# A change to a kernel

A Trainium2 kernel in raw Bass. Each change is traced through the code before it is run; then its result is given, and at the end why.

## The inputs

From the reference program:

~~~python
D_MODEL = 1024
BATCH = 1
SEQ = 2048
DEPTH = 1
CHUNK = 64
SSD_EXPAND = 2
SSD_INNER = SSD_EXPAND * D_MODEL
SSD_HEADDIM = 64
SSD_HEADS = SSD_INNER // SSD_HEADDIM
SSD_GROUPS = 4
SSD_STATE = 128
SSD_CONV = 4
SSD_CONV_DIM = SSD_INNER + 2 * SSD_GROUPS * SSD_STATE
DT_MIN = 0.001
DT_MAX = 0.1
SC_WIDTH = D_MODEL
SC_CONV = 3
N_BRANCHES = 2
_S0 = SSD_INNER
_S1 = _S0 + SSD_CONV_DIM
_S2 = _S1 + SSD_HEADS
_S3 = _S2 + SC_WIDTH
_S4 = _S3 + SC_WIDTH
_S5 = _S4 + SC_WIDTH
IN_DIM = _S5 + N_BRANCHES * D_MODEL
IN_SPLITS = (_S0, _S1, _S2, _S3, _S4, _S5)
N_EXPERTS = 32
TOP_K = 4
EXPERT_FF = D_MODEL
SWIGLU_LIMIT = 7.0
SWIGLU_ALPHA = 1.702
DN_ALPHA = (2.0 * DEPTH) ** 0.25
DN_BETA = (8.0 * DEPTH) ** -0.25
LN_EPS = 1e-5
RMS_EPS = 1e-5
N_ADA = 6
kernel_name = 'hybrid_ssd_shortconv_moe_deepnorm'
_drawn_inputs = setup_inputs
def setup_inputs(seed: int = 0) -> dict:
    key = jax.random.key(seed)
    ks = jax.random.split(key, 26)
    L, D = DEPTH, D_MODEL
    def nrm(k, shape, scale):
        return jax.random.normal(k, shape, jnp.float32) * scale
    dt0 = jnp.exp(jax.random.uniform(ks[7], (L, SSD_HEADS), jnp.float32,
                                     minval=math.log(DT_MIN), maxval=math.log(DT_MAX)))
    return {
        'x': nrm(ks[0], (BATCH, SEQ, D), 1.0),
        'c': nrm(ks[1], (BATCH, D), 1.0),
        'w_ada': nrm(ks[2], (L, D, N_ADA * D), D ** -0.5),
        'b_ada': nrm(ks[3], (L, N_ADA * D), 0.02),
        'w_in': nrm(ks[4], (L, D, IN_DIM), D ** -0.5),
        'conv_ssd_w': nrm(ks[5], (L, SSD_CONV, SSD_CONV_DIM), SSD_CONV ** -0.5),
        'conv_ssd_b': nrm(ks[6], (L, SSD_CONV_DIM), 0.02),
        'dt_bias': dt0 + jnp.log(-jnp.expm1(-dt0)),
        'a_log': jnp.log(jax.random.uniform(ks[8], (L, SSD_HEADS), jnp.float32, minval=1.0, maxval=16.0)),
        'd_skip': 1.0 + nrm(ks[9], (L, SSD_HEADS), 0.02),
        'ssd_norm_w': 1.0 + nrm(ks[10], (L, SSD_INNER), 0.02),
        'w_ssd_out': nrm(ks[11], (L, SSD_INNER, D), DN_BETA * SSD_INNER ** -0.5),
        'conv_short_w': nrm(ks[12], (L, SC_CONV, SC_WIDTH), SC_CONV ** -0.5),
        'w_short_out': nrm(ks[13], (L, SC_WIDTH, D), DN_BETA * SC_WIDTH ** -0.5),
        'b_gate': nrm(ks[14], (L, N_BRANCHES * D), 0.02),
        'w_o': nrm(ks[15], (L, D, D), DN_BETA * D ** -0.5),
        'ln1_g': 1.0 + nrm(ks[16], (L, D), 0.02),
        'ln1_b': nrm(ks[17], (L, D), 0.02),
        'w_router': nrm(ks[18], (L, D, N_EXPERTS), D ** -0.5),
        'b_router': nrm(ks[19], (L, N_EXPERTS), 0.01),
        'w_gu': nrm(ks[20], (L, N_EXPERTS, D, 2 * EXPERT_FF), D ** -0.5),
        'b_gu': nrm(ks[21], (L, N_EXPERTS, 2 * EXPERT_FF), 0.02),
        'w_down': nrm(ks[22], (L, N_EXPERTS, EXPERT_FF, D), DN_BETA * EXPERT_FF ** -0.5),
        'b_down': nrm(ks[23], (L, N_EXPERTS, D), 0.02),
        'ln2_g': 1.0 + nrm(ks[24], (L, D), 0.02),
        'ln2_b': nrm(ks[25], (L, D), 0.02),
    }
def setup_inputs(seed=0):
    import zlib
    import numpy as np
    out = dict(_drawn_inputs(seed))
    spreads = {}
    factors = {'conv_ssd_b': 8.0,
     'd_skip': 25.625,
     'ssd_norm_w': 24.592,
     'b_gate': 8.0,
     'b_router': 4.356,
     'b_gu': 8.0,
     'b_down': 8.0,
     'ln2_g': 8.285,
     'ln2_b': 8.033}
    for name, (base, spread) in spreads.items():
        noise = np.random.default_rng([zlib.crc32(name.encode()), seed]).standard_normal(out[name].shape)
        drawn = base * np.exp(spread * noise) if base else spread * noise
        out[name] = __import__('jax').numpy.asarray(drawn.astype(out[name].dtype))
    for name, factor in factors.items():
        out[name] = (out[name] * factor).astype(out[name].dtype)
    return out
~~~

## The kernel

This version passes the check below. Parts that the changes do not touch are left out, as marked.

~~~python
import math
from contextlib import ExitStack
import concourse.bass as bass
from concourse import mybir
F32 = mybir.dt.float32
F32R = mybir.dt.float32r
I32 = mybir.dt.int32
F16 = mybir.dt.float16
U32 = mybir.dt.uint32
ALU = mybir.AluOpType
ACT = mybir.ActivationFunctionType
AX = mybir.AxisListType
P = 128
D = 1024
SEQ = 2048
KD = D // P
TT = SEQ // P
INNER = 2 * D
HEADS = 32
HD = 64
# ... lines 21 to 23 left out
CONV = 4
SCONV = 3
EXPERTS = 32
TOPK = 4
FF = D
# ... lines 29 to 31 left out
DN_ALPHA = 2.0 ** 0.25
EPS = 1e-5
BANK = 512
# ... lines 35 to 45 left out
MOE_TILES = SEQ * TOPK // P + EXPERTS
# ... lines 47 to 50 left out
ADA_G1, ADA_SH2, ADA_SC2, ADA_G2 = range(4)
# ... lines 52 to 55 left out
def wait(eng, sem, value):
    if isinstance(value, int) and value <= 0:
        return
    eng.wait_ge(sem, value)
def apart(eng, S):
    eng.sem_inc(S.passed, 1)
# ... lines 62 to 85 left out
        self.eng, self.sem, self.n, self.k = eng, sem, 0, 0
# ... lines 87 to 95 left out
    def sb(name, shape, dt=F32):
        return ctx.enter_context(nc.sbuf_tensor(f"{phase}_{name}", shape, dt))
# ... lines 98 to 106 left out
class Rows:
    GROUP = 4
    W = GROUP * BANK
# ... lines 110 to 113 left out
        sb, ps = stack(ctx, nc, "mod")
# ... lines 115 to 126 left out
    def store(self, pool, S, g):
        pool.wait_ge(self.row_added, g)
        for j in range(self.GROUP):
            b = (g - 1) * self.GROUP + j
            apart(pool, S)
            pool.dma_start(S.ada_d[0:1, b * BANK:(b + 1) * BANK], self.strip(self.bias[g - 1], j)).then_inc(self.row_out, 16)
        pool.wait_ge(self.row_out, 16 * self.GROUP * g)
def steps_of(pe, M, h_hi, h_lo, cols, ks=range(KD)):
# ... lines 135 to 140 left out
def project_bank(pe, S, w_hi, w_lo, h_hi, h_lo, b, ks=range(KD)):
    cols = slice(b * BANK, (b + 1) * BANK)
# ... lines 143 to 146 left out
def front(nc, A, S, sem, sems, M, h_hi, h_lo):
    with ExitStack() as ctx:
        sb, ps = stack(ctx, nc, "nin")
        R = 4
        GROUP = 4
        W = GROUP * BANK
# ... lines 153 to 163 left out
        mv = [sb(f"mv{i}", [P, 2]) for i in range(R)]
        sd = [sb(f"sd{i}", [P, 1]) for i in range(R)]
        rs = [sb(f"rs{i}", [P, 1]) for i in range(R)]
# ... lines 167 to 169 left out
        KH = KD // 2
        psT = [ps(f"t{i}", [P, KH, P]) for i in range(2)]
        psC = S.psP0[:, 3 * BANK:3 * BANK + BANK // P * GROUP].rearrange("p (m j) -> p m j", j=GROUP)
        x_in = sems("nin_x", R)
        small_in, col_in, consts, silu_done, first_kept, turned, biased, table, bias_in, bias_zero, plus_one, dt_rounded, dt_split = (
# ... lines 175 to 177 left out
        halves, stats, sqrt_done, inverse, normed, transposed, modulated, rounded, split = (
            sem(f"nin_{n}") for n in ("halves", "stats", "sqrt", "inverse", "normed", "transposed", "modulated", "rounded", "split"))
        def chunks_with(t):
            return range(PARTS + 2 * t, PARTS + 2 * t + 2)
        with nc.Block() as block:
# ... lines 183 to 308 left out
            def _(act):
                def root(t):
# ... lines 311 to 347 left out
            def _(dve):
# ... lines 349 to 363 left out
                def low(t):
                    dve.wait_ge(rounded, t + 1)
                    cols = slice(t * P, (t + 1) * P)
# ... lines 367 to 379 left out
                shift, scale = slice(SH1, SH1 + KD), slice(SC1, SC1 + KD)
# ... lines 381 to 401 left out
def decay(nc, A, S, sem, sems, M, h_hi, h_lo):
    with ExitStack() as ctx:
        sb, ps = stack(ctx, nc, "dec")
        W = TT * HEADS
# ... lines 406 to 412 left out
        zero = sb("zero", [P, W])
# ... lines 414 to 419 left out
        dt_done, link, exp_a, exp_v, ln_u, la_ready, sums, turned, copied, tail = (
# ... lines 421 to 497 left out
        sb, _ = stack(ctx, nc, "prj")
# ... lines 499 to 520 left out
        S.yo, S.late = S.kept("y", [P, 2, BANK]), S.kept("late", [P, 3, BANK])
        scan_tiles(nc, A, S, sem, sems, h_hi, h_lo, w_hi, w_lo, gb, w_split, done, load_w, round_w, split_w)
def whole_tiles(nc, A, S, sem, sems, h_hi, h_lo, w_hi, w_lo, gb, params, w_split, done, load_w, round_w, split_w):
    with ExitStack() as ctx:
        sb, ps = stack(ctx, nc, "prj")
# ... lines 526 to 533 left out
        stored = sems("prj_stored", 2)
        filled, act_out, act_part, drained, link = (
            sem("prj_filled"), sem("prj_act_out"), sem("prj_act_part"), sem("prj_drained"), sem("prj_link"))
        zero = sb("zero", [P, D])
# ... lines 538 to 556 left out
        with nc.Block() as block:
# ... lines 558 to 599 left out
            def _(act):
# ... lines 601 to 606 left out
                def xbc(n, i, s):
                    ahead(n, s)
                    wait(act, stored[s], 8 * (ROW_XBC + i - s))
                    act.activation(ob[s][:], psP[s][:], ACT.Identity, bias=cb[:, bass.ds(i, 1)],
                                   scale=cw[:, bass.ds(i * CONV + CONV - 1, 1)]).then_inc(act_part, 1)
                    act.wait_ge(drained, n + 1)
                    act.activation(ob[s][:], ob[s][:], ACT.Silu).then_inc(act_out, 1)
                def z(n, i, s):
                    ahead(n, s)
                    act.wait_ge(stored[s], 8 * (Z_STORED + i - s))
                    if isinstance(i, int) and i == N_Z - 1:
                        for b in range(TB):
                            cols = slice(b * BANK, (b + 1) * BANK)
# ... lines 620 to 689 left out
            def _(pool):
                def store(m, s):
                    apart(pool, S)
                    pool.dma_start(S.rows_d[bass.ds(m * P, P), :], ob[s][:]).then_inc(stored[s], 16)
                def xbc(n, i, s):
                    pool.wait_ge(act_out, n + 1)
                    store(ROW_XBC + i, s)
                def z(n, i, s):
                    if isinstance(i, int) and i == N_Z - 1:
                        return
                    pool.wait_ge(act_out, n + (1 - 2 * N_SC))
                    store(ROW_Z + i, s)
                def short(n, i, s, part):
                    if part == 1:
                        pool.wait_ge(link, i * SCONV + (N_XBC * (CONV - 2) + SCONV))
# ... lines 705 to 714 stand in the diff
        GT = HG * HD // P
        UNITS = GROUPS * TT
        TB = SEQ // BANK
# ... lines 718 to 734 left out
        yo = [S.yo[:, i, :].rearrange("p (a t) -> p a t", a=GT) for i in range(2)]
# ... lines 736 to 739 left out
        psB = ps("b", [P, BANK])
# ... lines 741 to 772 left out
        with nc.Block() as block:
            @block.sync
            def _(sp):
                def load_x(u):
                    g, c = place(u)
                    s, cols = u % 2, slice(c * P, (c + 1) * P)
# ... lines 779 to 827 left out
            def _(pe):
# ... lines 829 to 854 left out
                def back(u):
# ... lines 856 to 862 left out
                    for h in range(HG):
                        rows, cols = slice(h % 2 * HD, (h % 2 + 1) * HD), slice(h // 2 * P, (h // 2 + 1) * P)
# ... lines 865 to 887 left out
            def _(act):
# ... lines 889 to 910 left out
                def keep_gate(B):
                    if not is_q(B):
# ... lines 913 to 915 left out
                        gate = n // 3 * 2 + n % 3
# ... lines 917 to 1011 left out
def branches(nc, A, S, sem, sems):
    with ExitStack() as ctx:
        sb, ps = stack(ctx, nc, "brn")
# ... lines 1015 to 1031 left out
        ta, stored = S.ta, S.mixin_out
# ... lines 1033 to 1035 left out
        psB = [ps(f"b{i}", [P, BANK]) for i in range(2)]
# ... lines 1037 to 1039 left out
        nw_in, rounded, low, summed, w_rounded, w_split, item_used, unit_done, ss_done, root_done, rstd_ready, part_a, \
            part_b, scaled, combined, gates_on = (sem(f"brn_{n}") for n in (
# ... lines 1042 to 1050 left out
        with nc.Block() as block:
# ... lines 1052 to 1112 left out
            def _(pool):
                def store(u, n, s, tb):
                    pool.wait_ge(combined, u + 1)
                    apart(pool, S)
                    pool.dma_start(S.mixin_d[bass.ds(n * P, P), tb * BANK:(tb + 1) * BANK], ta[s][:]).then_inc(stored[s], 16)
# ... lines 1118 to 1249 left out
def mix_out(nc, A, S, sem, sems):
    with ExitStack() as ctx:
        sb, ps = stack(ctx, nc, "mix")
        wo_hi = sb("wo_hi", [P, KD, D], F32R)
        wo_lo = sb("wo_lo", [P, KD, D], F32R)
        lg = sb("ln_g", [P, D])
        lb = sb("ln_b", [P, D])
# ... lines 1257 to 1259 left out
        def pair(name, shape, dt=F32):
            return [sb(f"{name}{i}", shape, dt) for i in range(2)]
        mt, mt_hi, mt_lo = S.m, pair("m_hi", [P, KD, P], F32R), pair("m_lo", [P, KD, P], F32R)
        R = 4
        C = 4
        def ring(name, shape, dt=F32):
            return [sb(f"{name}{i}", shape, dt) for i in range(R)]
# ... lines 1267 to 1272 stand in the diff
        psM = [ps(f"m{i}", [P, D]) for i in range(2)]
        KH = KD // 2
        psT = [ps(f"t{i}", [P, KH, P]) for i in range(2)]
        psL = ps("logits", [P, BANK])
        psR = ps("rank", [P, TT * EXPERTS])
        iota_e = sb("iota_e", [P, EXPERTS])
        idx, idxf = sb("idx", [P, 8], U32), sb("idxf", [P, TOPK])
        strict, ones = sb("strict", [P, P], F16), sb("ones", [P, P], F16)
        past = [sb(f"past{i}", [P, EXPERTS], F16) for i in range(C)]
# ... lines 1282 to 1288 stand in the diff
        CHOICE = 6
        m_rounded, m_split, mixed, gated, summed, halves, stats, root1, inv1, centred1, x1_ready, halves2, stats2, \
            root2, inv2, centred2, h_ready, turned, h_kept, routed, logits = (sem(f"mix_{n}") for n in (
                "m_rounded", "m_split", "mixed", "gated", "summed", "halves", "stats", "root1", "inv1", "centred1",
                "x1", "halves2", "stats2", "root2", "inv2", "centred2", "h", "turned", "h_kept", "routed", "logits"))
        with nc.Block() as block:
            @block.sync
            def _(sp):
# ... lines 1297 to 1318 left out
                for t in range(2, TT):
                    if t == TT - BANK // P:
                        for part in S.mixin_out:
                            sp.wait_ge(part, 16 * (D // P * SEQ // BANK // 2 - 1))
# ... lines 1323 to 1328 left out
            def _(pool):
                pool.iota(iota_e[:], [[1, EXPERTS]], base=0, channel_multiplier=0, allow_small_or_imprecise_dtypes=True).then_inc(made, 1)
                pool.memset(ones[:], 1.0).then_inc(made, 1)
                pool.memset(past[0][:], 0.0).then_inc(made, 1)
                pool.wait_ge(made, 3)
                pool.affine_select(out=strict[:], in_=ones[:], pattern=[[1, P]], compare_op=ALU.is_gt, fill=0.0,
# ... lines 1335 to 1350 stand in the diff
                def round_m(t):
                    act.wait_ge(t_in[t % 2], 16 * (t // 2 + 1))
                    wait(act, mixed, 2 * (t - 1))
                    act.copy(mt_hi[t % 2][:], mt[t % 2][:]).then_inc(m_rounded, 1)
                def first_root(t):
                    act.wait_ge(stats, t + 1)
                    act.activation(sd[t % R][:], mv[t % R][:, 1:2], ACT.Sqrt, bias=S.eps[:]).then_inc(root1, 1)
# ... lines 1358 to 1363 stand in the diff
                        act.wait_ge(turned, 2 * t + half + 1)
                        act.copy(hT[t % 2][:, half * KH:(half + 1) * KH, :], psT[half][:]).then_inc(h_kept, 1)
                round_m(0)
                for k in range(KD):
                    act.wait_ge(wo_in[k % NWO], 16 * (k // NWO + 1))
                    act.copy(wo_hi[:, k, :], wo[k % NWO][:]).then_inc(wo_rounded, 1)
                for t in range(TT + 2):
# ... lines 1371 to 1373 left out
                        first_root(t - 1)
                    if t >= 2:
# ... lines 1376 to 1381 stand in the diff
                    s, cols = t % 2, slice(half * BANK, (half + 1) * BANK)
                    for n, (x, w) in enumerate(((mt_hi, wo_hi), (mt_hi, wo_lo), (mt_lo, wo_hi))):
                        last = pe.matmul(psM[s][:, cols], x[s][:, k, :], w[:, k, cols], start=(k == 0 and n == 0),
# ... lines 1385 to 1416 left out
                def rank(q):
                    cols = slice(q * EXPERTS, (q + 1) * EXPERTS)
# ... lines 1419 to 1424 left out
                def count():
# ... lines 1426 to 1445 left out
            def _(dve):
# ... lines 1447 to 1449 left out
                def residual(t):
# ... lines 1451 to 1455 left out
                    for part in range(parts):
                        cols = slice(part * D // parts, (part + 1) * D // parts)
# ... lines 1458 to 1462 left out
                def first_moments(t):
                    s = t % R
                    for half in range(2):
                        dve.wait_ge(summed, t + 1 + (half if t == TT - 1 else 0))
                        dve.bn_stats(st[s][:, half, :], r[:, half * BANK:(half + 1) * BANK]).then_inc(halves, 1)
                def first_centre(t):
                    s = t % R
                    dve.wait_ge(halves, 2 * (t + 1))
                    apart(dve, S)
                    dve.bn_aggr(mv[s][:], st[s][:]).then_inc(stats, 1)
                    dve.wait_ge(stats, t + 1)
                    dve.scalar_tensor_tensor(out=r[:], in0=r[:], scalar=mv[s][:, 0:1], in1=lg[:], op0=ALU.subtract,
                                             op1=ALU.mult).then_inc(centred1, 1)
                def first_scale(t):
                    s = t % R
                    dve.wait_ge(root1, t + 1)
# ... lines 1479 to 1485 stand in the diff
                    s = t % R
                    dve.wait_ge(x1_ready, t + 1)
                    for half in range(2):
                        dve.bn_stats(st2[s][:, half, :], x1[s][:, half * BANK:(half + 1) * BANK]).then_inc(halves2, 1)
                def second_centre(t):
# ... lines 1491 to 1495 left out
                    wait(dve, h_out[s], 16 * (t // R))
                    wait(dve, turned, 2 * (t - R + 1))
# ... lines 1498 to 1586 left out
def route(nc, A, S, sem, sems):
    with ExitStack() as ctx:
        sb, ps = stack(ctx, nc, "rt")
# ... lines 1590 to 1621 left out
        iotas, link, negated, exped, dense_ready, owned, owners, tabled, flagged, rowed, token_picks, listed = (
# ... lines 1623 to 1625 left out
        with nc.Block() as block:
            @block.gpsimd
            def _(pool):
# ... lines 1629 to 1632 left out
                pool.iota(spare[:], [[1, 1]], base=SEQ, channel_multiplier=1, allow_small_or_imprecise_dtypes=True).then_inc(iotas, 1)
            @block.tensor
            def _(pe):
                pe.wait_ge(owned, 1)
                pe.matmul(psE[:, 0:P], te_wide[:], S.ident[:], start=True, stop=True).then_inc(owners, 1)
                for j in range(J):
                    pe.wait_ge(token_picks, j // TOPK + 1)
                    pe.wait_ge(rowed, j // (J // G) + 1)
                    last = pe.matmul(psK[:, 0:MOE_COLS], pick_row[:, j, :], pick_col[:, j, :], start=j == 0, stop=j == J - 1)
# ... lines 1642 to 1647 stand in the diff
                for c, dst in enumerate(S.w_gu):
                    sp.dma_start(dst[:], A["w_gu_t"][bass.ds(own * GU_ROWS + c * P, P), :]).then_inc(S.gu_in[c], 16)
                sp.wait_ge(dense_ready, 1)
                apart(sp, S)
                sp.dma_start(S.dense_d.rearrange("(t p e) o -> p t (e o)", p=P, e=E),
                             S.dense[:].rearrange("p (t e) -> p t e", e=E)).then_inc(S.dense_out, 16)
            @block.scalar
            def _(act):
                act.wait_ge(negated, 1)
                for t in range(TT):
                    act.activation(grown[:, t, :], S.logits[:, t * E:(t + 1) * E], ACT.Exp, bias=least[:, t:t + 1]).then_inc(exped, 1)
# ... lines 1659 to 1664 left out
            def _(dve):
# ... lines 1666 to 1716 left out
                W = J // G
# ... lines 1718 to 1750 left out
def experts(nc, A, S, sem, sems):
    with ExitStack() as ctx:
        sb, ps = stack(ctx, nc, "moe")
        F2 = 2 * FF
        KF = FF // P
# ... lines 1756 to 1760 left out
        w_gu = S.w_gu
        w_dn = [sb(f"w_dn{k}", [P, CHUNK * U]) for k in range(DL)]
        b_gu, xs, rows, home_i = S.b_gu, S.xs, S.rows, S.home_i
# ... lines 1764 to 1777 stand in the diff
                sem(f"moe_{n}") for n in (
                    "bgu_in", "picked", "gu_hi", "gu_lo", "dn_hi", "dn_lo", "gu_used",
                    "dn_used", "h_turned", "h_hi", "h_lo", "g_added", "u_added", "u_cut", "gated",
                    "sig", "act", "a_turned", "a_hi", "a_lo", "rows_kept"))
        LEAD = 6
        AHEAD = 3
        def tiles(eng, step):
            count = eng.value_load(S.tiles[0:1, 0:1], min_val=SEQ * TOPK // P, max_val=MOE_TILES)
            def at(r, lag, fn, *more):
                if isinstance(r, int) and r < lag:
# ... lines 1788 to 1799 left out
        with nc.Block() as block:
            @block.gpsimd
            def _(pool):
                def fetch_tokens(i):
# ... lines 1804 to 1808 left out
                    pool.indirect_dma_start(xs[:], None, S.h2_d, bass.IndirectOffsetOnAxis(ap=tok_i[:], axis=0)).then_inc(x_in, 16)
                def store(i):
# ... lines 1811 to 1818 stand in the diff
                def fetch_prob(i):
                    wait(pool, rows_kept, i)
                    wait(pool, prob_in, 16 * i)
                    if isinstance(i, int) and i == 0:
                        pool.wait_ge(S.dense_out, 16)
# ... lines 1824 to 1827 left out
                    pool.indirect_dma_start(prob[:], None, S.dense_d, bass.IndirectOffsetOnAxis(ap=prob_i[:], axis=0)).then_inc(prob_in, 16)
                def step(at):
                    at(4, store)
                    at(3, fetch_prob)
                    at(0, fetch_tokens)
                count = tiles(pool, step)
# ... lines 1834 to 1955 left out
            def _(dve):
# ... lines 1957 to 1961 left out
                def gu_ahead(i):
                    if isinstance(i, int) and i == 0:
                        for n in range(AHEAD):
                            gu_unit(i, n)
                def gu_unit(i, n):
                    dve.wait_ge(gu_hi, GU * i + n + 1)
                    dve.tensor_tensor(w_lo[n % NB][:], raw(w_gu, n), w_hi[n % NB][:].bitcast(F32), ALU.subtract).then_inc(gu_lo, 1)
                def dn(i, units):
                    for n in units:
                        b = (GU + n) % NB
                        dve.wait_ge(dn_hi, DN * i + n + 1)
                        dve.tensor_tensor(w_lo[b][:], raw(w_dn, n), w_hi[b][:].bitcast(F32), ALU.subtract).then_inc(dn_lo, 1)
# ... lines 1974 to 1979 stand in the diff
                    dve.tensor_tensor(up[:], psG[:, FF:F2], b_gu[:, FF:F2], ALU.add).then_inc(u_added, 1)
                def gate_up(i):
                    dve.wait_ge(u_added, i + 1)
                    dve.tensor_scalar(up[:], up[:], LIMIT + 1.0, 1.0 - LIMIT, ALU.min, ALU.max).then_inc(u_cut, 1)
                    dve.wait_ge(u_cut, i + 1)
                    dve.wait_ge(g_added, i + 1)
                    dve.scalar_tensor_tensor(out=up[:], in0=gate[:], scalar=LIMIT, in1=up[:], op0=ALU.min, op1=ALU.mult).then_inc(gated, 1)
                def activate(i):
                    dve.wait_ge(sig_done, i + 1)
                    dve.wait_ge(gated, i + 1)
                    dve.scalar_tensor_tensor(out=up[:], in0=gate[:], scalar=SIG_AT_LIMIT, in1=up[:], op0=ALU.min, op1=ALU.mult).then_inc(act_ready, 1)
# ... lines 1991 to 2014 left out
            def _(sp):
# ... lines 2016 to 2037 left out
                def fetch_bias_gu(i):
                    fetch(i, [(b_gu, lambda e: S.b_gu_d[bass.ds(e, 1), :].to_broadcast([P, F2]), bgu_in, u_added, i)])
# ... lines 2040 to 2043 left out
                count = tiles(sp, step)
                for landed, past in ((gu_in, 16), (dn_in, 0), ([bgu_in], 16)):
                    for part in landed:
                        sp.wait_ge(part, 16 * count + past)
# ... lines 2048 to 2129 stand in the diff
                    for c in range(D // BANK):
                        cols = slice(c * BANK, (c + 1) * BANK)
                        pe.matmul(psB[t % B][:, cols], d_part[:, t * P:(t + 1) * P], b_part[:, cols], start=False, stop=True).then_inc(added, 1)
            @block.scalar
            def _(act):
# ... lines 2135 to 2163 stand in the diff
                        dve.bn_stats(st[s][:, half, :], psB[t % B][:, half * BANK:(half + 1) * BANK]).then_inc(halves, 1)
# ... lines 2165 to 2198 stand in the diff
        def sem(name):
            in_use.append(nc.alloc_semaphore(name=name))
            return in_use[-1]
# ... lines 2202 to 2205 left out
        def sems(name, n):
            return [sem(f"{name}{i}") for i in range(n)]
        def dram(name, shape, dt=F32):
            return nc.dram_tensor(name, shape, dt).ap()
        S = Shared()
        S.passed = nc.alloc_semaphore(name="passed")
        S.ada_d = dram("ada_scratch", (1, 4 * D))
        S.rows_d = dram("rows_scratch", (N_ROWS * P, SEQ))
# ... lines 2214 to 2220 stand in the diff
        S.dense_d = dram("dense_scratch", (SEQ * EXPERTS, 1))
        sb, _ = stack(top, nc, "keep")
        S.ident = sb("ident", [P, P])
        S.tri = sb("tri", [P, P])
        S.ones = sb("ones", [P, P])
        S.eps = sb("eps", [P, 1])
        S.bank_stores, S.y_stores = N_LATE * SEQ // BANK // 3, GROUPS * TT // 2
        S.y_out, S.bank_out, S.brn_w_in = ([nc.alloc_semaphore(name=f"{name}{i}") for i in range(n)]
                                           for name, n in (("y_out", 2), ("bank_out", 3), ("brn_w", 3)))
# ... lines 2230 to 2233 left out
        S.prj_w = kept("w0", [P, KD, P])
        S.brn_w, S.w0 = [S.prj_w], []
# ... lines 2236 to 2238 left out
        S.w_hi0, S.w_lo0 = S.w0
        with ExitStack() as ctx:
# ... lines 2241 to 2247 left out
            with ExitStack() as hctx:
# ... lines 2249 to 2256 left out
                S.psP0 = ps("p0", [P, SEQ])
                first_sbuf = hctx.enter_context(ExitStack())
                S.heads = first_sbuf.enter_context(nc.sbuf_tensor("first_heads", [HEADS, SEQ], F32, side="right"))
# ... lines 2260 to 2263 left out
                with ExitStack() as dctx:
                    M = Rows(dctx, nc, S, sem)
                    front(nc, A, S, sem, sems, M, h_hi, h_lo)
                    decay(nc, A, S, sem, sems, M, h_hi, h_lo)
# ... lines 2268 to 2276 stand in the diff
        S.expert = sb("expert", [P, MOE_COLS], I32)
        S.fresh = sb("fresh", [P, MOE_COLS], I32)
        S.tiles = sb("tiles", [P, 3], I32)
        with ExitStack() as mctx:
            sb, _ = stack(mctx, nc, "mix")
            S.wo, S.m = [sb(f"wo{i}", [P, D]) for i in range(4)], [sb(f"m{i}", [P, KD, P]) for i in range(2)]
            S.ta, S.mixin_out = [sb(f"out{i}", [P, BANK]) for i in range(2)], sems("brn_stored", 2)
            S.last_out = sem("brn_last_stored")
            S.wo_in, S.m_in = sems("mix_wo", 4), sems("mix_in", 2)
            in_use.extend(S.y_out + S.bank_out + S.brn_w_in)
            branches(nc, A, S, sem, sems)
# ... lines 2288 to 2293 stand in the diff
        S.spent = in_use[:]
# ... lines 2295 to 2304 stand in the diff
        combine(nc, A, S, sem, sems, out)
        in_use.append(S.passed)
        release_semaphores()
def layouts(i):
# ... lines 2309 to 2318 left out
    def col_tiles(w, width=P):
        rows, n = w.shape
# ... lines 2321 to 2358 left out
    arrays, A = {}, {}
# ... lines 2360 to 2362 left out
        A[name] = nc.dram_tensor(f"in_{name}", a.shape, mybir.dt.from_np(a.dtype), kind="ExternalInput").ap()
# ... lines 2364 to 2367 left out
~~~

## The check

Each version is built for the chip and then run in the instruction-level simulator with its race detector on. The run must end, and the outputs must be finite and agree with the reference within bounds. A version can fail by a data race, a semaphore race, a deadlock, NaN or inf, wrong values, a read of memory that it has not written, or a refusal by the build. The simulator fills memory that was never written with NaN and refuses most reads of bytes that still belong to an earlier tile. The race detector takes semaphore waits and drains, with what follows from them, as order. Queue order serves between TensorE's matmuls and transposes, except in the row-tile case below; on another engine it does not order a compute instruction's write after an earlier compute instruction's read, whatever the distance. It also counts as data races, when nothing orders them, two engines on one PSUM bank and 32-partition quadrant, reads included; two matmuls from different row tiles of one tiling mode into one bank and quadrant; and two Pool instructions in which different Q7 cores both read or both write the same 16 partitions, the cores being counted from each operand's start partition. A wait on an engine's compute instruction covers its earlier compute instructions. Most reads of SBUF or PSUM bytes last written under another tensor's name are refused, padding included.

## Change 1, to the kernel above

~~~diff
--- before.py
+++ after.py
@@ -705,10 +705,9 @@
                         store(ROW_Q + i, s)
                 pool.memset(zero[:], 0.0).then_inc(zeroed, 1)
                 pool.wait_ge(zeroed, 1)
-                for t in range(TT + 1):
-                    pool.dma_start(S.sum_d[t * P:(t + 1) * P, :], zero[:]).then_inc(filled, 16)
+                pool.dma_start(S.sum_d[SEQ:SEQ + P, :], zero[:]).then_inc(filled, 16)
                 kinds(pool, xbc, z, short)
-                pool.wait_ge(filled, 16 * (TT + 1))
+                pool.wait_ge(filled, 16)
 def scan_tiles(nc, A, S, sem, sems, h_hi, h_lo, w_hi, w_lo, gb, w_split, done, load_w, round_w, split_w):
     with ExitStack() as ctx:
         sb, ps = stack(ctx, nc, "ssd")
@@ -1267,6 +1266,7 @@
         wr = sb("w_router", [P, KD, EXPERTS])
         br = sb("b_router", [P, EXPERTS])
         xt, r, x1, xn = ring("x", [P, D]), sb("r", [P, D]), ring("x1", [P, D]), ring("xn", [P, D])
+        ax = pair("ax", [P, D])
         st, mv, sd, rs = ring("st", [P, 2, 6]), ring("mv", [P, 2]), ring("sd", [P, 1]), ring("rs", [P, 1])
         st2, mv2, sd2, rs2 = ring("st2", [P, 2, 6]), ring("mv2", [P, 2]), ring("sd2", [P, 1]), ring("rs2", [P, 1])
         hT = [wo[i][:].rearrange("p (k t) -> p k t", k=KD) for i in range(2)]
@@ -1282,7 +1282,8 @@
         ranks = sb("ranks", [P, TOPK, EXPERTS])
         par_in, wo_rounded, wo_split = (sem(f"mix_{n}") for n in ("params", "wo_rounded", "wo_split"))
         wo_in, t_in = S.wo_in, S.m_in
-        x1_out, h_out = sems("mix_x1_out", R), sems("mix_h_out", R)
+        ax_out, h_out = sems("mix_ax_out", 2), sems("mix_h_out", R)
+        x1_scaled = sem("mix_x1_scaled")
         x_in = sems("mix_x_in", R)
         made, choice, ranked, weighed, rank_kept, counted = (sem(f"mix_{n}") for n in (
             "made", "choice", "ranked", "weighed", "rank_kept", "counted"))
@@ -1335,16 +1336,17 @@
                                    base=0, channel_multiplier=-1).then_inc(made, 1)
                 def store(t):
                     s = t % R
-                    pool.wait_ge(x1_ready, t + 1)
+                    pool.wait_ge(x1_scaled, t + 1)
                     apart(pool, S)
-                    pool.dma_start(S.x1_d[t * P:(t + 1) * P, :], x1[s][:]).then_inc(x1_out[s], 16)
+                    pool.dma_start(S.sum_d[t * P:(t + 1) * P, :], ax[t % 2][:]).then_inc(ax_out[t % 2], 16)
                     pool.wait_ge(h_ready, t + 1)
                     apart(pool, S)
                     pool.dma_start(S.h2_d[t * P:(t + 1) * P, :], xn[s][:]).then_inc(h_out[s], 16)
                 for t in range(TT):
                     store(t)
+                for s in range(2):
+                    pool.wait_ge(ax_out[s], 16 * TT // 2)
                 for s in range(R):
-                    pool.wait_ge(x1_out[s], 16 * TT // R)
                     pool.wait_ge(h_out[s], 16 * TT // R)
             @block.scalar
             def _(act):
@@ -1358,6 +1360,10 @@
                 def second_root(t):
                     act.wait_ge(stats2, t + 1)
                     act.activation(sd2[t % R][:], mv2[t % R][:, 1:2], ACT.Sqrt, bias=S.eps[:]).then_inc(root2, 1)
+                def scale_x1(t):
+                    act.wait_ge(x1_ready, t + 1)
+                    wait(act, ax_out[t % 2], 16 * (t // 2))
+                    act.activation(ax[t % 2][:], x1[t % R][:], ACT.Identity, scale=DN_ALPHA).then_inc(x1_scaled, 1)
                 def keep_h(t):
                     wait(act, routed, t - 1)
                     for half in range(2):
@@ -1376,6 +1382,7 @@
                         keep_h(t - 2)
                     if 1 <= t <= TT:
                         second_root(t - 1)
+                        scale_x1(t - 1)
             @block.tensor
             def _(pe):
                 def mix_step(t, half, k):
@@ -1479,7 +1486,7 @@
                     dve.reciprocal(rs[s][:], sd[s][:]).then_inc(inv1, 1)
                     dve.wait_ge(inv1, t + 1)
                     dve.wait_ge(centred1, t + 1)
-                    wait(dve, x1_out[s], 16 * (t // R))
+                    wait(dve, x1_scaled, t - R + 1)
                     dve.scalar_tensor_tensor(out=x1[s][:], in0=r[:], scalar=rs[s][:], in1=lb[:], op0=ALU.mult,
                                              op1=ALU.add).then_inc(x1_ready, 1)
                 def second_moments(t):
@@ -1642,6 +1649,7 @@
                 last.then_inc(listed, 1)
             @block.sync
             def _(sp):
+                sp.dma_start(S.g2[:], S.ada_d[0, ADA_G2 * D:(ADA_G2 + 1) * D].partition_broadcast(P)).then_inc(S.g2_in, 16)
                 sp.wait_ge(tabled, 1)
                 apart(sp, S)
                 own = sp.value_load(S.expert[0:1, 0:1], min_val=0, max_val=E - 1)
@@ -1764,14 +1772,14 @@
         w_hi, w_lo = ([sb(f"{n}{i}", [P, U], F32R) for i in range(NB)] for n in ("w_hi", "w_lo"))
         hT_hi, hT_lo = sb("hT_hi", [P, KD, P], F32R), sb("hT_lo", [P, KD, P], F32R)
         aT_hi, aT_lo = sb("aT_hi", [P, KF, P], F32R), sb("aT_lo", [P, KF, P], F32R)
-        gate, up = sb("gate", [P, FF]), sb("up", [P, FF])
         tok_i = sb("tok_i", [P, 1], I32)
         psG = ps("gu", [P, F2])
         psD = ps("down", [P, D])
         psT = ps("t", [P, KD, P])
         prob_i, prob = sb("prob_i", [P, 1], I32), sb("prob", [P, 1])
+        gate, up = sb("gate", [P, FF]), sb("up", [P, FF])
         prob_at, prob_in = sem("moe_prob_at"), sem("moe_prob")
-        x_in, stored, homed = sem("moe_x"), S.stored, sem("moe_homed")
+        x_in, stored, homed, rows_gated = sem("moe_x"), S.stored, sem("moe_homed"), sem("moe_rows_gated")
         gu_in, dn_in = S.gu_in, sems("moe_dn_in", DL)
         bgu_in, picked, gu_hi, gu_lo, dn_hi, dn_lo, gu_used, dn_used, h_turned, \
             h_hi, h_lo, g_added, u_added, u_cut, gated, sig_done, act_ready, a_turned, a_hi, a_lo, rows_kept = (
@@ -1811,8 +1819,12 @@
                     wait(pool, stored, 16 * i)
                     apart(pool, S)
                     pool.tensor_copy(home_i[:], S.slot_home[:, bass.ds(i, 1)]).then_inc(homed, 1)
+                    if isinstance(i, int) and i == 0:
+                        pool.wait_ge(S.g2_in, 16)
+                    pool.wait_ge(rows_kept, i + 1)
+                    pool.tensor_tensor(rows[:], rows[:], S.g2[:], ALU.mult).then_inc(rows_gated, 1)
                     pool.wait_ge(homed, i + 1)
-                    pool.wait_ge(rows_kept, i + 1)
+                    pool.wait_ge(rows_gated, i + 1)
                     apart(pool, S)
                     pool.indirect_dma_start(S.sum_d, bass.IndirectOffsetOnAxis(ap=home_i[:], axis=0), rows[:], None,
                                             compute_op=ALU.add).then_inc(stored, 16)
@@ -1974,6 +1986,8 @@
                 def add_bias(i):
                     dve.wait_ge(gu_used, GU * (i + 1))
                     dve.wait_ge(bgu_in, 16 * (i + 1))
+                    if isinstance(i, int) and i == 0:
+                        dve.wait_ge(S.dense_out, 16)
                     wait(dve, act_ready, i)
                     dve.tensor_tensor(gate[:], psG[:, 0:FF], b_gu[:, 0:FF], ALU.add).then_inc(g_added, 1)
                     wait(dve, a_turned, i)
@@ -2048,82 +2062,85 @@
                         apart(sp, S)
                 sp.wait_ge(gu_lo, GU * count)
                 apart(sp, S)
-                for t in range(TT):
-                    sp.dma_start(S.rows_of(t), S.x1_d[t * P:(t + 1) * P, :]).then_inc(S.x1_in[t // 4], 16)
-                sp.wait_ge(u_added, count)
+                sp.wait_ge(S.dense_out, 16)
                 apart(sp, S)
-                sp.dma_start(b_gu[:, 0:D], S.ada_d[0, ADA_G2 * D:(ADA_G2 + 1) * D].partition_broadcast(P)).then_inc(S.last_in, 16)
-                sp.dma_start(b_gu[:, D:F2], A["ln2_g"][0].partition_broadcast(P)).then_inc(S.last_in, 16)
-                sp.wait_ge(x_in, 16 * count + 32)
-                apart(sp, S)
-                sp.dma_start(xs[:], A["ln2_b"][0].partition_broadcast(P)).then_inc(S.last_in, 16)
+                for i in range(3):
+                    sp.dma_start(S.dense3[:, :, i, :], S.dense_d.rearrange("(t p e) o -> p t (e o)", p=P, e=EXPERTS)).then_inc(S.dense_in, 16)
+                for i in range(3):
+                    sp.dma_start(S.b_dn[i * EXPERTS:(i + 1) * EXPERTS, :], A["b_down"]).then_inc(S.bdn_in, 16)
+                sp.dma_start(S.last_g, A["ln2_g"][0].partition_broadcast(P)).then_inc(S.last_in, 16)
+                sp.dma_start(S.last_b, A["ln2_b"][0].partition_broadcast(P)).then_inc(S.last_in, 16)
 def combine(nc, A, S, sem, sems, out):
     with ExitStack() as ctx:
         sb, ps = stack(ctx, nc, "fin")
         R = 6
         Y = 4
         B = 4
+        LAST = TT - 1
         def ring(name, n, shape, dt=F32):
             return [sb(f"{name}{i}", shape, dt) for i in range(n)]
         acc, yo = ring("acc", R, [P, D]), ring("y", Y, [P, D])
         st, mv, sd, rs = (ring(n, Y, w) for n, w in (("st", [P, 2, 6]), ("mv", [P, 2]), ("sd", [P, 1]), ("rs", [P, 1])))
-        g2, lg, lb = S.b_gu[:, 0:D], S.b_gu[:, D:2 * D], S.xs[:]
+        g2, lg, lb, b_dn = S.g2, S.last_g, S.last_b, S.b_dn
         E3 = 3 * EXPERTS
-        b_dn = sb("b_dn", [E3, D])
         b_part = sb("b_part", [E3, D], F32R)
         b_high = sb("b_high", [E3, D], F32R)
-        dense3 = sb("dense3", [P, TT, 3, EXPERTS])
         d_part = sb("d_part", [E3, SEQ], F32R)
         d_high = sb("d_high", [E3, SEQ], F32R)
-        alpha = sb("alpha", [P, P])
         sums = ps("sums", [P, B * D])
         psT = sums[0:E3, 2 * D:2 * D + SEQ]
         psB = [sums[:, i * D:(i + 1) * D] for i in range(B)]
-        bdn_in, alpha_ready, bdn_gated, copied, bdn_high, bdn_ready, turned, dense_high, dense_ready, taken, gated, added, \
-            halves, stats, root, inverse, centred, ready = (sem(f"fin_{n}") for n in (
-                "b_dn", "alpha", "b_dn_gated", "copied", "b_dn_high", "b_dn_ready", "turned", "dense_high", "dense_ready",
-                "taken", "gated", "added", "halves", "stats", "root", "inverse", "centred", "ready"))
+        bdn_gated, bdn_high, bdn_ready, turned, dense_high, dense_ready, taken, added, \
+            halves, stats, root, inverse, centred, scaled, ready = (sem(f"fin_{n}") for n in (
+                "b_dn_gated", "b_dn_high", "b_dn_ready", "turned", "dense_high", "dense_ready",
+                "taken", "added", "halves", "stats", "root", "inverse", "centred", "scaled", "ready"))
         row_in, stored = sems("fin_rows", R), sems("fin_stored", Y)
         with nc.Block() as block:
             @block.gpsimd
             def _(pool):
-                pool.wait_ge(S.last_in, 48)
-                for t in range(TT):
-                    pool.wait_ge(row_in[t % R], 16 * (t // R + 1))
-                    pool.tensor_tensor(acc[t % R][:], acc[t % R][:], g2, ALU.mult).then_inc(gated, 1)
+                pool.wait_ge(S.last_in, 32)
+                for t in range(LAST):
+                    pool.wait_ge(scaled, t + 1)
+                    pool.tensor_tensor(yo[t % Y][:], yo[t % Y][:], lb, ALU.add).then_inc(ready, 1)
             @block.sync
             def _(sp):
                 def load_acc(t):
                     wait(sp, taken, t - R + 1)
                     apart(sp, S)
                     sp.dma_start(acc[t % R][:], S.sum_d[t * P:(t + 1) * P, :]).then_inc(row_in[t % R], 16)
-                for i in range(3):
-                    sp.dma_start(b_dn[i * EXPERTS:(i + 1) * EXPERTS, :], A["b_down"]).then_inc(bdn_in, 16)
+                def store(t):
+                    sp.wait_ge(ready, t + 1)
+                    apart(sp, S)
+                    sp.dma_start(out[t * P:(t + 1) * P, :], yo[t % Y][:]).then_inc(stored[t % Y], 16)
                 count = sp.value_load(S.tiles[0:1, 0:1], min_val=SEQ * TOPK // P, max_val=MOE_TILES)
                 sp.wait_ge(S.stored, 16 * count)
                 apart(sp, S)
+                for t in range(R):
+                    load_acc(t)
                 for t in range(TT):
-                    load_acc(t)
+                    if t + R < TT:
+                        load_acc(t + R)
+                    store(t)
+                for s in range(Y):
+                    sp.wait_ge(stored[s], 16 * TT // Y)
+                    apart(sp, S)
             @block.tensor
             def _(pe):
-                pe.wait_ge(copied, 3)
+                def rows_of(t):
+                    pe.wait_ge(row_in[t % R], 16 * (t // R + 1))
+                    for c in range(D // BANK):
+                        cols = slice(c * BANK, (c + 1) * BANK)
+                        last = pe.matmul(psB[t % B][:, cols], S.ident[:], acc[t % R][:, cols], start=True, stop=False)
+                    last.then_inc(taken, 1)
+                pe.wait_ge(S.dense_in, 48)
                 for t in range(TT):
-                    last = pe.transpose(psT[:, t * P:(t + 1) * P], dense3[:, t, :, :].rearrange("p a e -> p (a e)"), S.ident[:])
+                    last = pe.transpose(psT[:, t * P:(t + 1) * P], S.dense3[:, t, :, :].rearrange("p a e -> p (a e)"), S.ident[:])
                 last.then_inc(turned, 1)
-                pe.wait_ge(alpha_ready, 1)
                 for t in range(TT):
                     if t == 2:
                         pe.wait_ge(dense_ready, 2)
-                    wait(pe, ready, t - B + 1)
-                    pe.wait_ge(S.x1_in[t // 4], 64)
-                    for c in range(D // BANK):
-                        cols = slice(c * BANK, (c + 1) * BANK)
-                        pe.matmul(psB[t % B][:, cols], alpha[:], S.rows_of(t)[:, cols], start=True, stop=False)
-                    pe.wait_ge(gated, t + 1)
-                    for c in range(D // BANK):
-                        cols = slice(c * BANK, (c + 1) * BANK)
-                        last = pe.matmul(psB[t % B][:, cols], S.ident[:], acc[t % R][:, cols], start=False, stop=False)
-                    last.then_inc(taken, 1)
+                    wait(pe, scaled, t - B + 1)
+                    rows_of(t)
                     if t == 0:
                         pe.wait_ge(dense_ready, 2)
                         pe.wait_ge(bdn_ready, 3)
@@ -2135,29 +2152,27 @@
                 def take_root(t):
                     act.wait_ge(stats, t + 1)
                     act.activation(sd[t % Y][:], mv[t % Y][:, 1:2], ACT.Sqrt, bias=S.eps[:]).then_inc(root, 1)
-                def store(t):
-                    act.wait_ge(ready, t + 1)
-                    apart(act, S)
-                    act.dma_start(out[t * P:(t + 1) * P, :], yo[t % Y][:]).then_inc(stored[t % Y], 16)
+                def scale(t):
+                    act.wait_ge(centred, t + 1)
+                    act.wait_ge(inverse, t + 1)
+                    wait(act, stored[t % Y], 16 * (t // Y))
+                    act.activation(yo[t % Y][:], psB[t % B], ACT.Identity, scale=rs[t % Y][:, 0:1]).then_inc(scaled, 1)
+                act.wait_ge(bdn_gated, 1)
+                act.copy(b_high[:], b_dn).then_inc(bdn_high, 1)
                 act.wait_ge(turned, 1)
                 act.copy(d_high[:], psT).then_inc(dense_high, 1)
-                act.wait_ge(bdn_gated, 1)
-                act.copy(b_high[:], b_dn[:]).then_inc(bdn_high, 1)
-                act.wait_ge(dense_high, 1)
-                act.copy(d_part[0:2 * EXPERTS, :], d_high[0:2 * EXPERTS, :].bitcast(F32)).then_inc(dense_ready, 1)
                 act.wait_ge(bdn_high, 1)
                 act.copy(b_part[0:EXPERTS, :], b_high[0:EXPERTS, :].bitcast(F32)).then_inc(bdn_ready, 1)
                 act.copy(b_part[2 * EXPERTS:E3, :], b_high[2 * EXPERTS:E3, :].bitcast(F32)).then_inc(bdn_ready, 1)
-                for t in range(TT + 3):
-                    if t < TT:
-                        take_root(t)
-                    if t >= 3:
-                        store(t - 3)
-                for s in range(Y):
-                    act.wait_ge(stored[s], 16 * TT // Y)
+                act.wait_ge(dense_high, 1)
+                act.copy(d_part[0:2 * EXPERTS, :], d_high[0:2 * EXPERTS, :].bitcast(F32)).then_inc(dense_ready, 1)
+                for t in range(TT):
+                    take_root(t)
+                    if t > 0:
+                        scale(t - 1)
             @block.vector
             def _(dve):
-                def blend(t):
+                def moments(t):
                     s = t % Y
                     for half in range(2):
                         dve.wait_ge(added, 2 * t + half + 1)
@@ -2165,34 +2180,34 @@
                     dve.wait_ge(halves, 2 * (t + 1))
                     apart(dve, S)
                     dve.bn_aggr(mv[s][:], st[s][:]).then_inc(stats, 1)
-                def finish(t):
-                    s = t % Y
+                def invert(t):
                     dve.wait_ge(root, t + 1)
-                    dve.reciprocal(rs[s][:], sd[s][:]).then_inc(inverse, 1)
-                    dve.scalar_tensor_tensor(out=psB[t % B], in0=psB[t % B], scalar=mv[s][:, 0:1], in1=lg, op0=ALU.subtract,
+                    dve.reciprocal(rs[t % Y][:], sd[t % Y][:]).then_inc(inverse, 1)
+                def centre(t):
+                    dve.wait_ge(stats, t + 1)
+                    dve.scalar_tensor_tensor(out=psB[t % B], in0=psB[t % B], scalar=mv[t % Y][:, 0:1], in1=lg, op0=ALU.subtract,
                                              op1=ALU.mult).then_inc(centred, 1)
-                    dve.wait_ge(centred, t + 1)
-                    dve.wait_ge(inverse, t + 1)
-                    wait(dve, stored[s], 16 * (t // Y))
-                    dve.scalar_tensor_tensor(out=yo[s][:], in0=psB[t % B], scalar=rs[s][:], in1=lb, op0=ALU.mult,
-                                             op1=ALU.add).then_inc(ready, 1)
-                for i in range(3):
-                    dve.tensor_copy(dense3[:, :, i, :], S.dense[:].rearrange("p (t e) -> p t e", e=EXPERTS)).then_inc(copied, 1)
-                dve.tensor_scalar(alpha[:], S.ident[:], DN_ALPHA, None, ALU.mult).then_inc(alpha_ready, 1)
-                dve.wait_ge(bdn_in, 48)
-                dve.wait_ge(S.last_in, 48)
-                dve.tensor_tensor(b_dn[:], b_dn[:], g2[0:E3, :], ALU.mult).then_inc(bdn_gated, 1)
+                dve.wait_ge(S.bdn_in, 48)
+                dve.wait_ge(S.g2_in, 16)
+                dve.tensor_tensor(b_dn, b_dn, g2[0:E3, :], ALU.mult).then_inc(bdn_gated, 1)
                 low, mid = slice(2 * EXPERTS, E3), slice(EXPERTS, 2 * EXPERTS)
-                dve.wait_ge(dense_high, 1)
-                dve.tensor_tensor(d_part[low, :], psT[low, :], d_high[low, :].bitcast(F32), ALU.subtract).then_inc(dense_ready, 1)
                 dve.wait_ge(bdn_high, 1)
                 dve.wait_ge(bdn_gated, 1)
                 dve.tensor_tensor(b_part[mid, :], b_dn[mid, :], b_high[mid, :].bitcast(F32), ALU.subtract).then_inc(bdn_ready, 1)
-                for t in range(TT + 1):
-                    if t < TT:
-                        blend(t)
+                dve.wait_ge(dense_high, 1)
+                dve.tensor_tensor(d_part[low, :], psT[low, :], d_high[low, :].bitcast(F32), ALU.subtract).then_inc(dense_ready, 1)
+                dve.wait_ge(S.last_in, 32)
+                for t in range(TT):
+                    moments(t)
                     if t > 0:
-                        finish(t - 1)
+                        invert(t - 1)
+                    centre(t)
+                invert(LAST)
+                dve.wait_ge(inverse, TT)
+                dve.wait_ge(centred, TT)
+                wait(dve, stored[LAST % Y], 16 * (LAST // Y))
+                dve.scalar_tensor_tensor(out=yo[LAST % Y][:], in0=psB[LAST % B], scalar=rs[LAST % Y][:], in1=lb, op0=ALU.mult,
+                                         op1=ALU.add).then_inc(ready, 1)
 def build(nc, A, out):
     with ExitStack() as top:
         in_use = []
@@ -2214,7 +2229,6 @@
         S.sums_d = dram("sums_scratch", (1, TT * HEADS * P))
         S.y_d = dram("y_scratch", (INNER, SEQ))
         S.mixin_d = dram("mixin_scratch", (D, SEQ))
-        S.x1_d = dram("x1_scratch", (SEQ, D))
         S.h2_d = dram("h2_scratch", (SEQ, D))
         S.b_gu_d = dram("b_gu_scratch", (EXPERTS, 2 * FF))
         S.sum_d = dram("sum_scratch", (SEQ + P, D))
@@ -2268,9 +2282,6 @@
                 project(nc, A, S, sem, sems, h_hi, h_lo, first_psum, first_sbuf)
         release_semaphores()
         sb, _ = stack(top, nc, "keep")
-        S.probs = sb("probs", [P, TT * TOPK])
-        S.logits = sb("logits", [P, TT * EXPERTS])
-        S.dense = S.logits
         S.slot_token = sb("slot_token", [P, MOE_COLS], I32)
         S.slot_home = sb("slot_home", [P, MOE_COLS], I32)
         S.slot_prob = sb("slot_prob", [P, MOE_COLS], I32)
@@ -2288,6 +2299,8 @@
             across.close()
             def routed(name, shape, dt=F32):
                 return routing.enter_context(nc.sbuf_tensor(f"route_{name}", shape, dt, side="right"))
+            S.logits = routed("logits", [P, TT * EXPERTS])
+            S.dense = S.logits
             S.hot, S.chosen = routed("hot", [P, TT, TOPK, EXPERTS], F16), routed("chosen", [P, TT, EXPERTS], F16)
             S.top, S.rank, S.count = routed("top", [P, TT, 8]), routed("rank", [P, TT * TOPK]), routed("count", [P, EXPERTS])
             mix_out(nc, A, S, sem, sems)
@@ -2295,10 +2308,13 @@
         in_use.clear()
         sb, _ = stack(top, nc, "keep")
         S.w_gu = [sb(f"w_gu{c}", [P, D * 2 * FF // GU_ROWS]) for c in range(GU_ROWS // P)]
-        S.gu_in, S.x1_in = sems("gu_in", len(S.w_gu)), sems("x1_in", len(S.w_gu))
+        S.gu_in = sems("gu_in", len(S.w_gu))
         S.b_gu, S.xs, S.rows, S.home_i = sb("b_gu", [P, 2 * FF]), sb("xs", [P, D]), sb("rows", [P, D]), sb("home_i", [P, 1], I32)
-        S.dense_out, S.stored, S.last_in = sem("dense_out"), sem("moe_stored"), sem("last_in")
-        S.rows_of = lambda t: S.w_gu[t // 4][:, t % 4 * D:(t % 4 + 1) * D]
+        S.g2 = sb("g2", [P, D])
+        S.dense_out, S.stored, S.g2_in, S.dense_in, S.bdn_in, S.last_in = (
+            sem(n) for n in ("dense_out", "moe_stored", "g2_in", "dense_in", "b_dn_in", "last_in"))
+        S.dense3 = S.w_gu[0][:, 0:TT * 3 * EXPERTS].rearrange("p (t a e) -> p t a e", t=TT, a=3)
+        S.last_g, S.last_b, S.b_dn = S.w_gu[1][:, 0:D], S.w_gu[1][:, D:2 * D], S.w_gu[2][0:3 * EXPERTS, 0:D]
         route(nc, A, S, sem, sems)
         routing.close()
         experts(nc, A, S, sem, sems)
~~~

### Trace

1. Hunks in diff order.
 - Project: Pool zeroes only `sum_d[SEQ:SEQ+P]`; `filled` goes to 16.
 - Mix: `ax` pair, `ax_out`, `x1_scaled`; `store` writes `ax` to `sum_d`; ACT `scale_x1`; the DVE guard on `x1` moves to `x1_scaled`.
 - Route: SP loads `S.g2` under `g2_in`.
 - Experts: `gate`, `up` are allocated last; Pool multiplies `rows` by `g2` (`rows_gated`); `add_bias` waits for `dense_out`; the SP tail loads `dense3`, `b_dn`, `last_g`, `last_b` into `w_gu[0..2]`.
 - Combine: alpha matmul and gating go; ACT scales PSUM into `yo`, Pool adds `lb`, SP stores; DVE finishes tile 15 alone.
 - Build: `x1_d` and `probs` go, `logits` moves to the right-side routing stack, `S.g2` and semaphores are added.

2. Who initialises `sum_d`? Rows 0..2047 come from `store(t)`, t = 0..15, 128 rows each; rows 2048..2175 come from the zero fill, waited with `filled` 16. Mix ends with `ax_out[s]` at 16*16//2 = 128, that is 8 DMAs per slot. The spare iota has base SEQ, so padding lands in the zeroed rows. Every row is written once before the accumulates.

3. Ring `ax`, two slots. `scale_x1(0)` and `(1)` wait for no store; `scale_x1(2)` waits for `ax_out[0]` >= 16, `scale_x1(15)` for `ax_out[1]` >= 112, the seven stores 1..13. One semaphore per slot means each count names one set of DMAs. `x1[s]` at t = 4 waits for `x1_scaled` >= 1, the read by tile 0. Could ACT and Pool lock? Pool reaches the `ax` DMA of tile t-2 after `h_ready` >= t-2 and `x1_scaled` >= t-1, which need of ACT only earlier instructions. There is no cycle.

4. `S.logits` is freed by `routing.close()` while the dense store may still be in flight, as `route` does not wait for `dense_out`. Which expert tensor can lie on it? It is first on the right stack, so it has the top 16*32*4 = 2048 bytes. Left allocations reach that top only with their last tensor, `up` (4096 bytes). `up` is first written after `gate` in `add_bias`, behind `dve.wait_ge(S.dense_out, 16)` at tile 0. `prob` is no longer last. Covered.

5. `S.g2`: the DMA increments `g2_in` by 16. Pool waits for 16 before its first multiply, and DVE waits for it before gating `b_dn`. The Pool multiply has three SBUF operands from partition 0, waits for `rows_kept` >= i+1, and the scatter waits for `rows_gated` >= i+1. The producer's wait on `stored` for the next `rows` stands in omitted lines; the scatter completes after the multiply, so such a wait would cover both.

6. The SP tail of experts writes `w_gu` after the landed counts and `gu_lo` at GU*count. The targets are 1536 floats of `w_gu[0]`, 2048 of `w_gu[1]`, and 96 partitions by 1024 of `w_gu[2]`; each tensor has 4*1024 floats. These are subsets of the bytes that the old `rows_of` loads filled behind the same waits. `dense_d` is read after `dense_out`. The removed `x_in` wait protected the write of `xs`, which is gone too; whether Pool drains `x_in` is in omitted lines.

7. Combine setup. `dense_in` reaches 48 from three loads, `bdn_in` 48, `last_in` 32; each is waited for in full. `psT` is columns 2048..4095, banks 4..7. PE tiles 0 and 1 use banks 0..3, and t = 2 waits for `dense_ready` 2, one increment from ACT and one from DVE, a full sum. `bdn_ready` 3 is a full sum as well.

8. Combine rings. At t = 4 PE waits for `scaled` >= 1, so psB[0] was centred and read. At t = 15 it waits for `scaled` >= 12. DVE's `moments(4)` follows `added` from that PE work, which implies `scaled` 1 and `centred` 1, so `mv[0]` is free. `rs[3]` in `invert(15)` comes behind `added` of tile 15, hence behind `scaled` 12 and the read by tile 11. `sd[0]` at `take_root(4)` follows `scale(2)`, which waited for `inverse` 3. These places hold.

9. Who increments `ready`? Pool does for t = 0..14: `pool.tensor_tensor(yo[t % Y][:], yo[t % Y][:], lb, ALU.add).then_inc(ready, 1)`. DVE does once for tile 15: `op1=ALU.add).then_inc(ready, 1)`. SP waits for `ready` >= t+1 for every t, so for t = 0..14 the count should mean Pool's (t+1)th increment. Is DVE's increment ordered after Pool's fifteenth?

10. DVE's last waits are `inverse` 16, `centred` 16, and `stored[3]` >= 16*(15//4) = 48. The last needs stores 3, 7 and 11, so Pool's increments 1..12 have happened. `root` 16 comes from `take_root(15)`, which ACT issues after `scale(13)` and before `scale(14)`. Nothing here waits for Pool's additions 12, 13 or 14: PE waits for `scaled`, which ACT increments before Pool starts its add.

11. Follow one schedule. Pool has finished tiles 0..13 and `ready` is 14. DVE ends tile 15 and `ready` is 15. SP's `store(14)` waits for 15 and passes, with Pool's addition to `yo[2]` unstarted or in progress. The DMA then reads `yo[14 % 4]` while Pool writes it. With Pool at 13, `store(13)` can be released likewise. Does SP order protect it? No: SP issues `store(14)` on exactly this count. Does `scale(14)` protect it? It is no prerequisite of DVE's last op either. The Trainium skill's GPSIMD page gives about 4.5 us for a two-input fp32 add of 2048 elements, so Pool trailing by a tile is plausible.

12. Are two increments for one wait really possible, or is the final total all that matters? `ready` 16 for `store(15)` needs all sixteen and is sound. The waits at 13, 14 and 15 are partial counts over two unordered incrementers, so their meaning depends on timing.

13. Weighing. Mix, the freed logits, gating and the PSUM rings close on printed waits. The shared semaphore `ready` does not: DVE's increment can satisfy a wait meant for Pool's. The data race on `yo` is its consequence; the ambiguous wait itself comes first. The forecast is a semaphore race in combine's last tiles.

Verdict before the run: it fails with a semaphore race (chance of passing: 8 in 100).

### Result

The version failed with a semaphore race.

~~~text
SemaphoreRace: DVE (I-22883) increments semaphore 143:fin_ready from 15 to 16 and is not ordered after SP (I-22461)'s wait for it >= 13, which can be met by Pool (I-22362) (incremented it to 13) and also by this update: on hardware the wait may pass after either.
~~~

## Trying a fix

Steps 9 to 12 found this fault. SP I-22461 is `store(12)`, waiting for `ready` >= 13, which Pool's I-22362 meets; DVE's I-22883, tile 15's finish, also increments `fin_ready` and waits for none of Pool's last additions. DVE needs its own semaphore, which leaves `ready` to Pool alone.

~~~diff
--- before.py
+++ after.py
@@ -2096,4 +2096,5 @@
                 "taken", "added", "halves", "stats", "root", "inverse", "centred", "scaled", "ready"))
         row_in, stored = sems("fin_rows", R), sems("fin_stored", Y)
+        last_ready = sem("fin_last_ready")
         with nc.Block() as block:
             @block.gpsimd
@@ -2110,5 +2111,8 @@
                     sp.dma_start(acc[t % R][:], S.sum_d[t * P:(t + 1) * P, :]).then_inc(row_in[t % R], 16)
                 def store(t):
-                    sp.wait_ge(ready, t + 1)
+                    if t == LAST:
+                        sp.wait_ge(last_ready, 1)
+                    else:
+                        sp.wait_ge(ready, t + 1)
                     apart(sp, S)
                     sp.dma_start(out[t * P:(t + 1) * P, :], yo[t % Y][:]).then_inc(stored[t % Y], 16)
@@ -2208,5 +2212,5 @@
                 wait(dve, stored[LAST % Y], 16 * (LAST // Y))
                 dve.scalar_tensor_tensor(out=yo[LAST % Y][:], in0=psB[LAST % B], scalar=rs[LAST % Y][:], in1=lb, op0=ALU.mult,
-                                         op1=ALU.add).then_inc(ready, 1)
+                                         op1=ALU.add).then_inc(last_ready, 1)
 def build(nc, A, out):
     with ExitStack() as top:
~~~

Each `ready` count from 1 to 15 now names one Pool addition, and `store(15)` waits for the only increment of `last_ready`. DVE still waits for stores 3, 7 and 11 before it writes `yo[3]`, and those precede `store(15)` on SP, so no cycle appears. One semaphore more is needed, while combine has shed several. The remaining risk is a fault in the left-out expert lines that the first one hid. Chance of passing: 85 in 100.

The patched version passed the check.

The run confirms that with `ready` left to Pool and `last_ready` to DVE no race remains for the checker; the patched version was not run on a chip. The patch cures the fault and gives up no overlap and no part of the change, at the price of one semaphore. A DVE wait for `ready` >= 15 before its last operation would also serve, with more order than needed.

## Why change 1 failed

The message and the semantics of a wait for at least a count give the deciding rule: an increment that the wait did not count, and by which the wait can also be met, must be ordered after the wait, or after the increments that it counted. DVE's was ordered after neither.

Before the change, `finish` on DVE made every increment of `ready`, so the engine's own order tied each count to one tile. A chip is exposed as well: by the code and the message, the output DMA may read `yo` before Pool's addition. How often that happens is not run.

The trace in hindsight. Steps 9 to 12 decided it, and they hold: two engines on `ready`, DVE's last waits proving only twelve Pool additions, and the waits at 13, 14 and 15 left as partial counts. The message names the wait at 13, which step 12 includes; step 11 worked its schedule at 15.

Step 5 rested on omitted lines for the `stored` guard of `rows`, and step 6 for the drain of `x_in`. Step 4 assumed that `logits` heads the right-hand stack and that only `up` can reach it, without a printed space total. The patched version keeps all of these and passed, which settles them for the checker only.

To carry over. When a change splits the tiles' final operation between two engines, here Pool for tiles 0 to 14 and DVE for tile 15, but keeps one counting semaphore, check that the odd increment is ordered after every earlier partial wait on it, or after the increments which that wait counts, using the last semaphore value that the waits of the engine making it prove.
